# A change to a kernel

A Trainium2 kernel in raw Bass. Each change is traced through the code before it is run; then its result is given, and at the end why.

## The inputs

From the reference program:

~~~python
D_MODEL = 1024
BATCH = 1
SEQ = 128
DEPTH = 2
DEC_BATCH = 1
DEC_SEQ = 512
PAST_LEN = 128
GRID_W = 64
EPS = 1e-6
CONV_W = 512
CONV_K = 3
GLA_HEADS = 4
GLA_DK = 128
GLA_DV = 128
GLA_QK_W = GLA_HEADS * GLA_DK
GLA_W = GLA_HEADS * GLA_DV
GLA_RANK = 16
GLA_TAU = 16.0
GLA_CHUNK = 64
ATT_HEADS = 8
ATT_KV_HEADS = 2
ATT_GROUP = ATT_HEADS // ATT_KV_HEADS
HEAD_DIM = 64
ATT_W = ATT_HEADS * HEAD_DIM
KV_W = ATT_KV_HEADS * HEAD_DIM
WINDOW = 128
BLOCK = 128
ROPE_THETA = 10000.0
N_BRANCH = 3
BRANCH_W = 512
N_EXPERT_GROUPS = 4
EXPERTS_PER_GROUP = 4
N_EXPERTS = N_EXPERT_GROUPS * EXPERTS_PER_GROUP
TOP_K = 2
D_EXPERT = 256
SPLITS = (CONV_W, CONV_W, CONV_W, GLA_QK_W, GLA_QK_W, GLA_W, GLA_W, GLA_RANK, GLA_RANK, ATT_W, KV_W, KV_W, D_MODEL, D_MODEL, D_MODEL)
N_IN = sum(SPLITS)
NEG_INF = -1e30
kernel_name = "hybrid_diffusion_prefix_step"
_drawn_inputs = setup_inputs
def setup_inputs(seed: int = 0) -> dict:
    key = jax.random.key(seed)
    ks = jax.random.split(key, 27)
    D = D_MODEL
    def nrm(i, shape, scale):
        return jax.random.normal(ks[i], shape, jnp.float32) * scale
    return {
        "x_prompt": nrm(0, (BATCH, SEQ, D), 1.0),
        "x_sample": nrm(1, (DEC_BATCH, DEC_SEQ, D), 1.0),
        "state_gla": nrm(2, (DEC_BATCH, DEPTH, 2, GLA_HEADS, GLA_DK, GLA_DV), 0.5),
        "cache_k": nrm(3, (DEC_BATCH, DEPTH, PAST_LEN, ATT_KV_HEADS, HEAD_DIM), 1.0),
        "cache_v": nrm(4, (DEC_BATCH, DEPTH, PAST_LEN, ATT_KV_HEADS, HEAD_DIM), 1.0),
        "c": nrm(5, (DEC_BATCH, D), 1.0),
        "c_ctx": nrm(6, (D,), 1.0),
        "w_ada": nrm(7, (DEPTH, D, 6 * D), 0.5 * D ** -0.5),
        "b_ada": nrm(8, (DEPTH, 6 * D), 0.02),
        "norm1_g": 1.0 + nrm(9, (DEPTH, D), 0.02),
        "norm2_g": 1.0 + nrm(10, (DEPTH, D), 0.02),
        "w_in": nrm(11, (DEPTH, D, N_IN), D ** -0.5),
        "conv_w": nrm(12, (DEPTH, CONV_K, CONV_W), CONV_K ** -0.5),
        "gla_w_gate": nrm(13, (DEPTH, 2, GLA_RANK, GLA_QK_W), GLA_RANK ** -0.5),
        "gla_b_gate": 1.0 + nrm(14, (DEPTH, 2, GLA_QK_W), 0.5),
        "gla_norm_g": 1.0 + nrm(15, (DEPTH, GLA_W), 0.02),
        "attn_sink": nrm(16, (DEPTH, ATT_HEADS), 0.5),
        "w_branch": nrm(17, (DEPTH, N_BRANCH, BRANCH_W, D), BRANCH_W ** -0.5),
        "w_out": nrm(18, (DEPTH, D, D), D ** -0.5),
        "w_route_group": nrm(19, (DEPTH, D, N_EXPERT_GROUPS), D ** -0.5),
        "b_route_group": nrm(20, (DEPTH, N_EXPERT_GROUPS), 0.01),
        "w_route_expert": nrm(21, (DEPTH, D, N_EXPERTS), D ** -0.5),
        "b_route_expert": nrm(22, (DEPTH, N_EXPERTS), 0.01),
        "w_exp_gate": nrm(23, (DEPTH, N_EXPERTS, D, D_EXPERT), D ** -0.5),
        "w_exp_up": nrm(24, (DEPTH, N_EXPERTS, D, D_EXPERT), D ** -0.5),
        "w_exp_down": nrm(25, (DEPTH, N_EXPERTS, D_EXPERT, D), D_EXPERT ** -0.5),
        "final_norm_g": 1.0 + nrm(26, (D,), 0.02),
    }
def setup_inputs(seed=0):
    import zlib
    import numpy as np
    out = dict(_drawn_inputs(seed))
    spreads = {}
    factors = {'state_gla': 8.0,
     'cache_k': 3.459,
     'cache_v': 3.142,
     'norm2_g': 3.519,
     'gla_norm_g': 5.393,
     'attn_sink': 8.0,
     'b_route_group': 8.0,
     'b_route_expert': 8.0,
     'final_norm_g': 2.796}
    for name, (base, spread) in spreads.items():
        noise = np.random.default_rng([zlib.crc32(name.encode()), seed]).standard_normal(out[name].shape)
        drawn = base * np.exp(spread * noise) if base else spread * noise
        out[name] = jnp.asarray(drawn.astype(out[name].dtype))
    for name, factor in factors.items():
        out[name] = (out[name] * factor).astype(out[name].dtype)
    return out
~~~

## The kernel

This version passes the check below. Parts that the changes do not touch are left out, as marked.

~~~python
from contextlib import ExitStack
import numpy as np
import concourse.bass as bass
import concourse.mybir as mybir
F32 = mybir.dt.float32
F32R = mybir.dt.float32r
I32 = mybir.dt.int32
BF16 = mybir.dt.bfloat16
U32 = mybir.dt.uint32
ALU = mybir.AluOpType
ACT = mybir.ActivationFunctionType
AX = mybir.AxisListType
P = 128
DEPTH, D = 2, 1024
KC = D // P
SAMPLE, PROMPT = 512, 128
TOK = SAMPLE + PROMPT
TILES = TOK // P
PT = TILES - 1
# ... lines 20 to 22 left out
HEADS, DK, DV, CHUNK = 4, 128, 128, 64
# ... lines 24 to 29 left out
NG, EPG = 4, 4
NE = NG * EPG
FE = 256
SLOTS = P
BIG = 1e30
SET = 1
# ... lines 36 to 38 left out
ADA_BLOCKS = 6
ADA_PAIRS = ADA_BLOCKS // 2
# ... lines 41 to 89 left out
SLOT, LANDED, BEFORE = {}, {}, {}
# ... lines 91 to 102 left out
NEXT_V = 4
ROUND_UNITS = NE // 2 * EXU + NEXT_V
# ... lines 105 to 111 stand in the diff
for _name, _n in (("cos", SAMPLE), ("sin", SAMPLE), ("tri", P), ("ones", P), ("sel", 2 * P)):
    CONST[_name] = (_at, _n)
    _at += _n
CONST_COLS = _at
def shape_constants():
    t = np.zeros((P, CONST_COLS), np.float32)
    def put(name, v):
        a, n = CONST[name]
        t[:, a:a + n] = v
    r = np.arange(P)
    put("ident", np.eye(P))
    rot = np.zeros((P, P))
    half = HD // 4
    for m in range(P):
        rot[(m + half) if m % (2 * half) < half else (m - half), m] = -1.0 if m % (2 * half) < half else 1.0
# ... lines 127 to 132 stand in the diff
    strip[:, 0:P] = np.where(r[None, :] >= r[:, None], 0.0, -BIG)
    strip[:, 3 * P:] = np.where(r[None, :] <= r[:, None], 0.0, -BIG)
    put("strip", strip)
    s, c = (r % CHUNK)[:, None], np.arange(CHUNK)[None, :]
    put("fwd", s <= c)
    put("bwd", s >= c)
    put("prio", np.arange(NG, 0, -1)[None, :])
    put("base", (np.arange(NE) * SLOTS)[None, :])
    put("tokid", np.stack([np.broadcast_to(r[:, None], (P, TILES)), np.broadcast_to(P * np.arange(TILES), (P, TILES))], -1).reshape(P, 2 * TILES))
# ... lines 142 to 151 left out
def ds(a, n):
    return bass.ds(a, n)
def build(nc, a, out_yp, out_ys, out_st, out_ck, out_cv):
    with ExitStack() as ctx:
        ctx.enter_context(nc.allow_non_contiguous_dma(reason="small vectors, one element per partition"))
        sems = []
        def sem(name):
            sems.append(ctx.enter_context(nc.semaphore(name)))
            return sems[-1]
# ... lines 161 to 163 left out
        base = [(nc.sbuf_base + 63) // 64 * 64]
        def at(name, shape, dt, offset):
            return nc.alloc_sbuf_tensor_at(name, shape, dt, offset=offset)
# ... lines 167 to 170 left out
        def own(name, shape, dt=F32):
            return at(name, shape, dt, room((2 if dt == BF16 else 4) * int(np.prod(shape[1:]))))
        ROW = 4 * TOK
        o_ht = room(2 * KC * ROW)
# ... lines 175 to 178 left out
        raw = own("raw", [P, RAW, 1024])
        w_hi = own("w_hi", [P, SPL, 1024], F32R)
        w_lo = own("w_lo", [P, SPL, 1024], F32R)
        con = own("con", [P, CONST_RES])
        condT = own("condT", [P, KC, 2])
        conv_w = own("conv_w", [P, CONV_W // P, CONV_K])
# ... lines 185 to 191 stand in the diff
        tok_b = own("tok_b", [P, TILES, 2], BF16)
        info = own("info", [P, 2 * DEPTH + 2], I32)
        assert base[0] <= nc.sbuf_usable_end, (base[0], nc.sbuf_usable_end)
        def C(name):
            c, n = CONST[name]
            return con[:, c:c + n]
        ident, rot, iota, strip = (C(n) for n in ("ident", "rot", "iota", "strip"))
        tri_in = at("tri_in", [P, 2 * P], F32, o_ht)
        sel = at("sel", [P, 2, P], F32, o_ht + 8 * P)
# ... lines 201 to 210 left out
        gt = at("gt", [P, 2, D], F32, o_yhi + 8 * ROW)
# ... lines 212 to 220 left out
        otmp = at("otmp", [P, 2, 512], F32, o_ht + 8192)
# ... lines 222 to 258 left out
        assert tv_end + KCOLS * 4 + 4096 + 4 * ROW <= o_w + 16 * ROW
        sg = at("sg", [P, 2, TOK], F32, o_m)
# ... lines 261 to 266 stand in the diff
        xT_hi = at("xT_hi", [P, 2, KC, SLOTS], F32R, o_w)
        xT_lo = at("xT_lo", [P, 2, KC, SLOTS], F32R, o_w + 8192)
# ... lines 269 to 274 left out
        def rt(name, shape, dt=F32):
            o = _rt[0]
# ... lines 277 to 283 stand in the diff
        goh = rt("goh", [P, TILES, NG])
# ... lines 285 to 297 stand in the diff
        E1 = rt("E1", [P, TILES, NE])
        E2 = rt("E2", [P, TILES, NE])
        Em = rt("Em", [P, TILES, NE], BF16)
        rkm = rt("rkm", [P, TILES, NE])
        rpos = rt("rpos", [P, TILES, NE])
        rtmp = rt("rtmp", [P, TILES, NE])
        posf = rt("posf", [P, 2, TILES])
        rsel = rt("rsel", [P, 2, TILES])
        bsel = rt("bsel", [P, 2, TILES])
# ... lines 307 to 310 left out
        cmax = rt("cmax", [P, 1])
        cge = rt("cge", [P, 4])
        cr = rt("cr", [P, 1])
        crf = rt("crf", [P, 2])
# ... lines 315 to 320 left out
        ps = ctx.enter_context(nc.psum_tensor("ps", [P, 8, 512], F32))
# ... lines 322 to 333 left out
        mod_d = nc.dram_tensor("mod_scratch", (2, ADA_BLOCKS, D), F32, kind="Internal").ap()
# ... lines 335 to 347 left out
        s_ada, s_mrow = sem("ada_unit_used"), sem("mod_row_ready")
# ... lines 349 to 367 left out
        s_sig, s_zm, s_z = sem("merge_gate_ready"), sem("merge_branch_taken"), sem("z_ready")
        s_sigA, s_zA = sem("conv_gate_ready"), sem("conv_branch_taken")
# ... lines 370 to 375 stand in the diff
        r_hi, r_lo, r_used = sem("expert_unit_hi"), sem("expert_unit_lo"), sem("expert_unit_used")
        r_T, r_Thi, r_Tlo = sem("rows_transposed"), sem("xT_hi_ready"), sem("xT_ready")
# ... lines 378 to 460 left out
        def _(sp):
# ... lines 462 to 469 left out
            def wait_free(item):
                if item[0] == "unit":
                    sp.wait_ge(s_split, SET + item[1] * UNITS + item[2] + 1)
                elif item[0] == "ada":
                    sp.wait_ge(s_ada, SET + (item[1] * ADA_PAIRS + item[2] // 2) * KC + item[3] + 1)
                else:
                    sp.wait_ge(s_mrow, SET + item[1] * ADA_PAIRS + item[2] + 1)
            def load_ada(item):
                _, l, b, k = item
                j = SLOT[item]
                sp.dma_start(raw_slot(j), w_ada_u[ds(l * D + k * P, P), b * D:(b + 1) * D]).then_inc(raw_landed(j), 16)
# ... lines 481 to 488 left out
            def load_small(l):
# ... lines 490 to 495 left out
                        :, l * CONV_K + j, :]).then_inc(s_lay2, 16)
# ... lines 497 to 503 stand in the diff
            def load_unit(l, u):
                what, i = ORDER[u]
                slot, landed = raw[:, unit_slot(l, u), :], s_raw[unit_slot(l, u)]
                if what in ("v", "out"):
# ... lines 508 to 510 left out
                    sp.dma_start(dst, from_[:, ds(l * KC + 2 * j, 2), col:col + 512]).then_inc(landed, 16)
                elif what == "lr":
                    dst = slot[:, 0:KC * LRW].rearrange("p (k n) -> p k n", k=KC)
                    sp.dma_start(dst[:, :, 0:2 * RANK], w_in_u[:, ds(l * KC, KC), C_LF:C_LF + 2 * RANK]).then_inc(landed, 16)
                    sp.dma_start(dst[:, :, 2 * RANK:], w_in_u[:, ds(l * KC, KC), C_LB:C_LB + RANK]).then_inc(landed, 16)
                elif what == "Q":
                    dst = slot.rearrange("p (k g n) -> p k g n", k=KC, g=KVH)
                    for g in range(KVH):
                        col = C_TQ + HEAD_OF[KVH * i + g] * HD
                        sp.dma_start(dst[:, :, g, :], w_in_u[:, ds(l * KC, KC), col:col + HD]).then_inc(landed, 16)
# ... lines 521 to 524 left out
                elif what in ("yA", "yB"):
                    dst = slot[:, 0:4 * P].rearrange("p (k n) -> p k n", k=4)
                    b = 0 if what == "yA" else 1
                    sp.dma_start(dst, w_br_u[:, ds(l * 12 + 4 * b, 4), i * P:(i + 1) * P]).then_inc(landed, 16)
                else:
# ... lines 530 to 532 left out
                    sp.dma_start(dst, w_in_u[:, ds(l * KC, KC), col:col + P]).then_inc(landed, 16)
            for l in range(DEPTH):
                if l:
                    done = rounds_before(sp, l)
                for i, item in enumerate(ITEMS[l]):
# ... lines 538 to 542 left out
                    if l and i == 0:
                        sp.wait_ge(s_yg[1], 32 * done)
                        hold(sp)
                        for dst, b in ((modB, 0), (modA, 1)):
                            for g in range(2):
                                sp.dma_start(dst[:, g, :], mod_d[g:g + 1, b, :].broadcast_to([P, D])).then_inc(s_modl, 16)
# ... lines 549 to 560 left out
                sp.wait_ge(s_info, SET + l + 1)
# ... lines 562 to 564 left out
                if l + 1 < DEPTH:
                    sp.wait_ge(s_mrow, SET + (l + 1) * ADA_PAIRS + 1)
# ... lines 567 to 570 left out
                with sp.Fori(0, now) as r:
# ... lines 572 to 574 left out
                    def load(turn, j, e, q):
                        sp.wait_ge(r_lo, SET + g + turn * EXU + j + 1)
                        dst = raw_slot(j % EXU)
                        if q < 4:
                            c = (l * NE + e) * KC + 2 * q
                            dst = dst.rearrange("p (k i f) -> p k i f", k=2, i=2)
                            sp.dma_start(dst[:, :, 0, :], w_eg_u[:, ds(c, 2), :]).then_inc(s_rawx[j % EXU], 16)
                            sp.dma_start(dst[:, :, 1, :], w_eu_u[:, ds(c, 2), :]).then_inc(s_rawx[j % EXU], 16)
                        else:
                            c = (l * NE + e) * 2 + q - 4
                            sp.dma_start(dst[:, 0:512], w_ed_u[ds(c * P, P), 0:512]).then_inc(s_rawx[j % EXU], 16)
                            sp.dma_start(dst[:, 512:], w_ed_u[ds(c * P, P), 512:D]).then_inc(s_rawx[j % EXU], 16)
# ... lines 587 to 593 left out
                    def epilogue():
                        for q in (4, 5):
                            load(NE // 2 - 1, 6 + q, NE - 1, q)
                        for j in range(NEXT_V):
                            sp.wait_ge(r_lo, SET + g + NE // 2 * EXU + j + 1)
                            if l + 1 < DEPTH:
                                for kk in range(2):
                                    sp.dma_start(raw[:, j, 512 * kk:512 * kk + 512].rearrange("p (k n) -> p k n", k=1),
                                                 w_in_u[:, ds((l + 1) * KC + 2 * j + kk, 1), C_GV:C_GV + 512]).then_inc(s_rawx[j], 16)
# ... lines 603 to 607 left out
            sp.dma_start(gt[:, 0, :], a["final_norm_g"].rearrange("(o d) -> o d", o=1).broadcast_to([P, D])).then_inc(s_fg, 16)
# ... lines 609 to 612 left out
            sp.wait_ge(s_out, SET + 16 * (TILES + 2 * DEPTH))
            sp.wait_ge(s_sto, SET + 16 * 2 * HEADS * DEPTH)
# ... lines 615 to 620 stand in the diff
                n = u_cols(u)
                pool.wait_ge(s_raw[slot], unit_landed(l, u))
# ... lines 623 to 628 left out
                nc.gpsimd.tensor_tensor(lo[:, 0:n], raw[:, slot, 0:n], hi[:, 0:n].bitcast(F32),
                                        ALU.subtract).then_inc(s_split, 1)
            for l in range(DEPTH):
# ... lines 632 to 638 left out
                pool.wait_ge(s_info, SET + l + 1)
# ... lines 640 to 669 left out
        def _(act):
# ... lines 671 to 684 left out
            def store_mod(l, p):
                act.wait_ge(s_mrow, SET + l * ADA_PAIRS + p + 1)
                rows_ = mod_d.rearrange("g b (c n) -> g (b c) n", c=2)
                for g in range(2):
                    act.dma_start(rows_[g, 4 * p:4 * p + 4, :], mrow[g:P:32, :]).then_inc(s_mst, 16)
            def load_mod(dst, b, loaded):
                for g in range(2):
                    act.dma_start(dst[:, g, :], mod_d[g:g + 1, b, :].broadcast_to([P, D])).then_inc(loaded, 16)
            act.drain()
            for l in range(DEPTH):
                if l == 0:
                    for t in range(TILES):
                        act.wait_ge(s_x0[int(t >= 2)], SET + (32 if t < 2 else 48))
                        root(t, s_sd)
                        if t == 0:
                            act.wait_ge(s_bc, SET + 1)
                            nc.scalar.copy(modA[:, 0, :], pair(1, D)).then_inc(s_modc, 1)
                        elif t == 1:
                            act.wait_ge(s_bc, SET + 2)
                            nc.scalar.copy(modB[:, 1, :], pair(2, D)).then_inc(s_modc, 1)
                            nc.scalar.copy(modA[:, 1, :], pair(3, D)).then_inc(s_modc, 1)
# ... lines 706 to 712 left out
                def copy_v(t):
# ... lines 714 to 717 left out
                    nc.scalar.copy(v_sb[:, :, t, :], ps[:, t % PT, :].rearrange("p (h n) -> p h n", h=HEADS)).then_inc(s_v, 1)
                for t in range(TILES):
                    act.wait_ge(s_hps, SET + l * 2 * TILES + t + 1)
                    nc.scalar.copy(hT_hi[:, :, t * P:(t + 1) * P], pair(2 + t % 2, 1024).rearrange("p (k n) -> p k n", k=KC)).then_inc(s_hhi, 1)
                    if t:
                        copy_v(t - 1)
                    if t == 2:
                        for d in range(2):
                            act.dma_start(w_gate[2 * RANK * d:2 * RANK * d + RANK, :], a["gla_w_gate"].rearrange(
                                "l d r n -> (l d r) n")[ds(l * 2 * RANK + d * RANK, RANK), :]).then_inc(s_lay2, 16)
# ... lines 728 to 822 left out
                nc.scalar.copy(in_two(qraw[:, :]), two(3)).then_inc(s_kraw, 1)
# ... lines 824 to 828 left out
                nc.scalar.copy(kout[:, :], ps[:, 5, P:2 * P]).then_inc(s_kc, 1)
                act.wait_ge(s_kc, SET + l + 1)
                act.dma_start(out_ck[0, ds(l, 1)].rearrange("l p k d -> p (l k d)"), kout[:, :]).then_inc(s_out, 16)
                def q_chunk(c):
# ... lines 833 to 837 left out
                    nc.scalar.copy(in_two(qraw[:, :]), two(3)).then_inc(s_kraw, 1)
# ... lines 839 to 841 left out
                    nc.scalar.copy(qT[:, c % 2, SAMPLE:], qraw[:, SAMPLE:]).then_inc(s_qc, 1)
# ... lines 843 to 861 left out
                def probs_copy(p, b):
                    act.wait_ge(s_pt, SET + (l * PAIRS + p) * TILES + b + 1)
                    cols = ktiles(b) * P
                    nc.scalar.copy(pT[:, :, 0:cols], ps[:, 2:4, 0:cols]).then_inc(s_pte, 1)
# ... lines 866 to 907 left out
                load_mod(gt, 2, s_gtl)
                load_mod(modB, 3, s_modl)
                store_mod(l, 2)
                act.wait_ge(s_mst, SET + 32 * (l * ADA_PAIRS + 2))
                load_mod(modA, 4, s_modl)
# ... lines 913 to 929 stand in the diff
                if l + 1 < DEPTH:
                    store_mod(l + 1, 0)
                    act.wait_ge(s_mst, SET + 32 * (l + 1) * ADA_PAIRS)
                act.wait_ge(s_info, SET + l + 1)
# ... lines 934 to 936 left out
                with act.Fori(0, now) as r:
                    act.wait_ge(r_added[TILES - 1], SET + done + r)
                    g = done + r
                    def half(turn, j):
                        act.wait_ge(s_rawx[j % EXU], expert_landed(g, turn, j))
                        act.wait_ge(r_used, SET + g * ROUND_UNITS + turn * EXU + j + 1)
                        nc.scalar.copy(w_hi[:, j % SPL, :], raw_slot(j % EXU)).then_inc(r_hi, 1)
                    def turned_rows(turn, e):
                        act.wait_ge(r_T, SET + g * NE + turn * 2 + e + 1)
                        nc.scalar.copy(xT_hi[:, e % 2, :, :], pair(0, 1024).rearrange("p (k n) -> p k n", k=KC)).then_inc(r_Thi, 1)
# ... lines 947 to 949 left out
                    def result(turn, e):
                        act.wait_ge(r_used, SET + SPL + g * ROUND_UNITS + turn * EXU + (10 + 6 * e if e < 1 else EXU))
                        act.wait_ge(r_ys[e % 2], SET + (g * (NE // 2) + turn + e // 2) * 16)
                        nc.scalar.copy(yo[:, e % 2, :], pair(1, 1024)).then_inc(r_yo, 1)
                        act.wait_ge(r_yo, SET + g * NE + turn * 2 + e + 1)
                        act.dma_start(ye_d[ds((turn * 2 + e) * SLOTS, SLOTS), :], yo[:, e % 2, :]).then_inc(r_ys[e % 2], 16)
# ... lines 956 to 972 left out
                    def epilogue():
# ... lines 974 to 977 left out
                        for j in range(NEXT_V):
                            if l + 1 < DEPTH:
# ... lines 980 to 982 left out
                                nc.scalar.copy(hi_of(ring_of(j)), raw_slot(j)).then_inc(r_hi, 1)
# ... lines 984 to 996 left out
        def _(dve):
# ... lines 998 to 1000 left out
            gl = lambda t: 0 if t < PT else 1
            def norm_tile(l, which, t):
# ... lines 1003 to 1008 left out
                V.tensor_tensor(hbuf[:, t % 2, :], hbuf[:, t % 2, :], modB[:, gl(t), :], ALU.add).then_inc(s_h, 1)
# ... lines 1010 to 1012 left out
            V.tensor_copy(tok_b[:, :, :], C("tokid").rearrange("p (t i) -> p t i", i=2))
# ... lines 1014 to 1016 left out
            for l in range(DEPTH):
                def hT_low(t):
                    dve.wait_ge(s_hhi, SET + l * TILES + t + 1)
                    V.tensor_tensor(hT_lo[:, :, t * P:(t + 1) * P], pair(2 + t % 2, 1024).rearrange("p (k n) -> p k n", k=KC),
                                    hT_hi[:, :, t * P:(t + 1) * P].bitcast(F32), ALU.subtract).then_inc(s_hT, 1)
                def add_rows(l, p):
# ... lines 1023 to 1033 left out
                    ins.then_inc(s_mrow, 1)
# ... lines 1035 to 1182 left out
                def rope(j, dst):
# ... lines 1184 to 1189 left out
                    V.tensor_tensor(dst, rt1[:, :], rt2[:, :], ALU.add).then_inc(s_rope, 1)
# ... lines 1191 to 1217 left out
                def take_y(c):
# ... lines 1219 to 1225 left out
                    V.tensor_tensor(yT_lo[:, 8 + c, SAMPLE:], ps[:, 4, 0:P], yT_hi[:, 8 + c, SAMPLE:].bitcast(F32), ALU.subtract).then_inc(s_yc, 1)
# ... lines 1227 to 1249 left out
                for n in range(KC):
# ... lines 1251 to 1257 left out
                    V.tensor_tensor(zacc[:, :], zacc[:, :], zA[:, :], ALU.add).then_inc(s_zAu, 1)
# ... lines 1259 to 1266 left out
                    V.tensor_tensor(zT_lo[:, n, :], zacc[:, :], zT_hi[:, n, :].bitcast(F32), ALU.subtract).then_inc(s_z, 1)
                    if n % (KC // 2) == KC // 2 - 1:
                        add_rows(l, 1 + n // (KC // 2))
                for hf in range(2):
                    for t in range(TILES):
                        c0 = 512 * hf
                        dve.drain()
                        if hf == 0 and t == 0:
                            dve.wait_ge(s_xload, SET + 32 + 16 * l)
                            dve.wait_ge(s_gtl, SET + 64 * l + 32)
                        if t < PT:
# ... lines 1278 to 1284 stand in the diff
                            dve.wait_ge(s_sd, SET + (l * 2 + 1) * TILES + t + 1)
                            V.reciprocal(rstd[:, t:t + 1], sd[:, t:t + 1])
                            dve.drain()
                            if t == 0:
# ... lines 1289 to 1363 stand in the diff
                hold(dve)
                with dve.Fori(0, now) as r:
                    def slots(e0, e1):
                        dve.wait_ge(r_idx, SET + (done + r) * NE + e1)
                        V.tensor_reduce(stok[:, e0:e1], ps[:, 4 if e1 <= EARLY else 5, 2 * e0:2 * e1].rearrange("p (e i) -> p e i", i=2), AX.X, ALU.add)
                        dve.drain()
                        V.tensor_copy(sidx[:, e0:e1], stok[:, e0:e1]).then_inc(r_slots, 1)
                    for e in range(NE):
# ... lines 1372 to 1375 left out
                        V.tensor_tensor(onehot[:, e % ONEHOTS, :, :], iota.rearrange("p (o s) -> p o s", o=1).broadcast_to([P, TILES, SLOTS]),
                                        rkm[:, :, e:e + 1].broadcast_to([P, TILES, SLOTS]), ALU.is_equal).then_inc(r_oh, 1)
# ... lines 1378 to 1389 left out
                    V.tensor_tensor(wsel[:, 1, :], inr[:, 1, :], wt2[:, :, 0], ALU.mult).then_inc(r_slots, 1)
                    dve.drain()
                    g = done + r
                    def low(turn, j):
                        dve.wait_ge(r_hi, SET + g * ROUND_UNITS + turn * EXU + j + 1)
                        V.tensor_tensor(w_lo[:, j % SPL, :], raw_slot(j % EXU), w_hi[:, j % SPL, :].bitcast(F32), ALU.subtract).then_inc(r_lo, 1)
                    def turned_rows(turn, e):
                        dve.drain()
                        dve.wait_ge(r_Thi, SET + g * NE + turn * 2 + e + 1)
                        V.tensor_tensor(xT_lo[:, e % 2, :, :], pair(0, 1024).rearrange("p (k n) -> p k n", k=KC),
                                        xT_hi[:, e % 2, :, :].bitcast(F32), ALU.subtract).then_inc(r_Tlo, 1)
# ... lines 1401 to 1404 left out
                    def turned_hidden(turn, e):
# ... lines 1406 to 1410 left out
                        V.tensor_tensor(hidT_lo[:, e % 2, :, :], src, hidT_hi[:, e % 2, :, :].bitcast(F32), ALU.subtract).then_inc(r_hT, 1)
# ... lines 1412 to 1427 left out
                    def epilogue():
# ... lines 1429 to 1431 left out
                        for j in range(NEXT_V):
                            if l + 1 < DEPTH:
                                dve.wait_ge(r_hi, SET + g * ROUND_UNITS + NE // 2 * EXU + j + 1)
                                V.tensor_tensor(lo_of(ring_of(j)), raw_slot(j), hi_of(ring_of(j)).bitcast(F32), ALU.subtract).then_inc(r_lo, 1)
# ... lines 1436 to 1440 left out
                    for t in range(TILES):
# ... lines 1442 to 1447 left out
                        V.tensor_tensor(x[:, t, :], x[:, t, :], yg[:, t, 0, :], ALU.add).then_inc(r_added[t], 1)
# ... lines 1449 to 1451 left out
            for t in range(TILES):
# ... lines 1453 to 1457 left out
                V.scalar_tensor_tensor(x[:, t, :], x[:, t, :], rstd[:, t:t + 1], gt[:, 0, :], ALU.mult, ALU.mult).then_inc(s_fy, 1)
        @block.tensor
        def _(pe):
            pe.sem_inc(r_used, SPL)
            set_semaphores(pe, 4)
            mm = nc.tensor.matmul
# ... lines 1464 to 1476 left out
            def tokens(l, what, n, act_pair, bank, tile_done=None):
# ... lines 1478 to 1480 left out
                for kk in range(2):
                    k = 2 * j + kk
                    cols = slice(512 * kk, 512 * kk + 512)
                    for t in range(TILES):
                        for i, (w, h) in enumerate(passes(ring)):
                            ins = mm(ps[:, bank(t), :], act_pair[h][:, k, t * P:(t + 1) * P], w[:, cols],
                                     start=(k == 0 and i == 0), stop=(k == KC - 1 and i == 2))
                        if tile_done is not None and k == KC - 1 and t < PT:
                            ins.then_inc(tile_done, 1)
# ... lines 1490 to 1496 stand in the diff
                for c in range(4):
                    rows_ = raw_slot(SLOT["ada", l, 2 * p + c // 2, k])[:, 512 * (c % 2):512 * (c % 2) + 512]
                    ins = mm(ps[32 * c:32 * c + 2, ada_bank(l, p), :], condT[:, k, :], rows_, start=(k == 0), stop=(k == KC - 1))
                ins.then_inc(s_ada, 1)
            hT, yT, zT = (hT_hi, hT_lo), (yT_hi, yT_lo), (zT_hi, zT_lo)
# ... lines 1502 to 1506 left out
            for l in range(DEPTH):
                if l:
                    pe.wait_ge(s_info, SET + l)
                    before = rounds_before(pe, l)
                    pe.wait_ge(r_yo, SET + before * NE)
                if l == 0:
                    for k in range(KC):
                        ada_quad(0, 0, k)
                    pe.wait_ge(s_mrow, SET + 1)
# ... lines 1516 to 1773 left out
                for j in range(4):
                    tokens(l, "out", j, zT, lambda t: t, s_out_tile)
# ... lines 1776 to 1783 stand in the diff
                            pe.wait_ge(s_split, SET + l * UNITS + u + 1)
# ... lines 1785 to 1791 stand in the diff
                    else:
                        ins.then_inc(s_used, 4)
                def turn_h2(t):
                    pe.wait_ge(s_h, SET + (l * 2 + 1) * TILES + t + 1)
                    if t == 0:
                        pe.wait_ge(s_x1, SET + l * 2 * TILES + TILES)
                    if t >= 2:
                        pe.wait_ge(s_h2T, SET + l * TILES + t - 1)
                    for k in range(KC):
                        ins = tr(psf[:, 1024 * (t % 2) + k * P:1024 * (t % 2) + (k + 1) * P], hbuf[:, t % 2, k * P:(k + 1) * P], ident)
# ... lines 1802 to 1824 stand in the diff
                    for i in range(min(t + 1, TILES)):
                        ins = mm(ps[:, 6, t * NE:(t + 1) * NE], tri_b[:, 0:P] if i == t else tri_b[:, P:], Em[:, i, :], start=(i == 0), stop=(i == min(t, TILES - 1)))
                ins.then_inc(s_rk, 1)
                pe.wait_ge(s_info, SET + l + 1)
# ... lines 1829 to 1903 left out
    ins = {n: nc.dram_tensor(f"in_{n}", v.shape, F32, kind="ExternalInput").ap() for n, v in arrays.items()}
# ... lines 1905 to 1908 left out
~~~

## The check

Each version is built for the chip and then run in the instruction-level simulator with its race detector on. The run must end, and the outputs must be finite and agree with the reference within bounds. A version can fail by a data race, a semaphore race, a deadlock, NaN or inf, wrong values, a read of memory that it has not written, or a refusal by the build. The simulator fills memory that was never written with NaN and refuses most reads of bytes that still belong to an earlier tile. The race detector takes semaphore waits and drains, with what follows from them, as order. Queue order serves between TensorE's matmuls and transposes, except in the row-tile case below; on another engine it does not order a compute instruction's write after an earlier compute instruction's read, whatever the distance. It also counts as data races, when nothing orders them, two engines on one PSUM bank and 32-partition quadrant, reads included; two matmuls from different row tiles of one tiling mode into one bank and quadrant; and two Pool instructions in which different Q7 cores both read or both write the same 16 partitions, the cores being counted from each operand's start partition. A wait on an engine's compute instruction covers its earlier compute instructions. Most reads of SBUF or PSUM bytes last written under another tensor's name are refused, padding included.

## Change 1, to the kernel above

~~~diff
--- before.py
+++ after.py
@@ -105,7 +105,7 @@
 CONST = {}
 _at = 0
 for _name, _n in (("ident", P), ("rot", P), ("iota", P), ("strip", 4 * P), ("fwd", CHUNK),
-                  ("bwd", CHUNK), ("prio", NG), ("base", NE), ("tokid", 2 * TILES), ("cst", 2), ("thr", 4)):
+                  ("bwd", CHUNK), ("prio", NG), ("base", NE), ("tokid", 2 * TILES), ("cst", 2), ("thr", 4), ("fold", NG + NE)):
     CONST[_name] = (_at, _n)
     _at += _n
 CONST_RES = _at
@@ -127,6 +127,7 @@
     put("rot", rot)
     put("tri", (r[:, None] < r[None, :]).astype(np.float32))
     put("ones", 1.0)
+    put("fold", (r % 32)[:, None] == np.arange(NG + NE)[None, :])
     put("sel", np.repeat((r % 32)[:, None] == np.arange(2)[None, :], P, 1))
     put("iota", r[None, :])
     strip = np.zeros((P, 4 * P))
@@ -185,7 +186,7 @@
         b_gate = own("b_gate", [P, 2, HEADS])
         g_norm = own("g_norm", [P, HEADS])
         sink = own("sink", [P, AH])
-        w_rt = own("w_rt", [P, KC, NG + NE])
+        w_rt = own("w_rt", [P, KC, 32])
         b_rt = own("b_rt", [P, NG + NE])
         small = own("small", [P, 88])
         tri_b = own("tri_b", [P, 2 * P], BF16)
@@ -261,6 +262,7 @@
         zacc = at("zacc", [P, TOK], F32, o_m + 2 * ROW)
         zA = at("zA", [P, TOK], F32, o_m + 4 * ROW)
         h2T = at("h2T", [P, 2, KC, P], F32, o_ht)
+        lgT = at("lgT", [P, TILES, P], F32, o_ht + 12288)
         xg = at("xg", [P, 2, D], F32, o_ht + 8192)
         yg = at("yg", [P, TILES, 2, D], F32, o_ht)
         onehot = at("onehot", [P, ONEHOTS, TILES, SLOTS], BF16, o_ht + 16384)
@@ -277,7 +279,8 @@
             _rt[0] += (4 * int(np.prod(shape[1:])) + 31) // 32 * 32
             assert _rt[0] <= o_m + 3 * ROW
             return at(name, shape, dt, o)
-        lgt = rt("lgt", [P, TILES, NG + NE])
+        lgg = rt("lgg", [P, TILES, NG])
+        lge = rt("lge", [P, TILES * NG, EPG])
         gmax = rt("gmax", [P, TILES, 1])
         geq = rt("geq", [P, TILES, NG])
         gpk = rt("gpk", [P, TILES, NG])
@@ -285,13 +288,14 @@
         gex = rt("gex", [P, TILES, NG])
         gsum = rt("gsum", [P, TILES, 1])
         pgrp = rt("pgrp", [P, TILES, 1])
-        lsel4 = rt("lsel4", [P, TILES, EPG, NG])
-        lsel = rt("lsel", [P, TILES, EPG])
-        lsel2 = rt("lsel2", [P, TILES, EPG])
-        m1 = rt("m1", [P, TILES, 1])
-        m2 = rt("m2", [P, TILES, 1])
-        oh1 = rt("oh1", [P, TILES, EPG])
-        oh2 = rt("oh2", [P, TILES, EPG])
+        lrest = rt("lrest", [P, TILES * NG, EPG])
+        eeq = rt("eeq", [P, TILES * NG, EPG])
+        epk = rt("epk", [P, TILES * NG, EPG])
+        etop = rt("etop", [P, TILES * NG, 1])
+        m1 = rt("m1", [P, TILES * NG, 1])
+        m2 = rt("m2", [P, TILES * NG, 1])
+        oh1 = rt("oh1", [P, TILES * NG, EPG])
+        oh2 = rt("oh2", [P, TILES * NG, EPG])
         e21 = rt("e21", [P, TILES, 1])
         wt1 = rt("wt1", [P, TILES, 1])
         wt2 = rt("wt2", [P, TILES, 1])
@@ -370,6 +374,7 @@
         s_zAs, s_zAl, s_zAu = sem("conv_branch_stored"), sem("conv_branch_loaded"), sem("conv_branch_added")
         s_h2s = [sem(f"h2_stored{i}") for i in range(2)]
         s_x1, s_h2T, s_rl = sem("x_mixed"), sem("h2T_copied"), sem("router_logits")
+        s_lt, s_ltc = sem("logit_parts"), sem("logit_parts_copied")
         s_gx, s_gxe, s_rM, s_rk, s_info = sem("router_shifted"), sem("router_exps"), sem("routes_ready"), sem("ranks_ready"), sem("rounds_known")
         r_oh, r_idx, r_slots = sem("onehot_ready"), sem("slot_step_done"), sem("slots_ready")
         r_xg = [gather_sem(f"slot_rows_loaded{i}") for i in range(2)]
@@ -497,7 +502,7 @@
                 sp.dma_start(sink[:, :], a["attn_sink"][ds(l, 1), :].broadcast_to([P, AH])).then_inc(s_lay2, 16)
                 sp.dma_start(w_rt[:, :, 0:NG], a["w_route_group"].rearrange("l (k p) n -> p (l k) n", p=P)[
                     :, ds(l * KC, KC), :]).then_inc(s_lay2, 16)
-                sp.dma_start(w_rt[:, :, NG:], a["w_route_expert"].rearrange("l (k p) n -> p (l k) n", p=P)[
+                sp.dma_start(w_rt[:, :, NG:NG + NE], a["w_route_expert"].rearrange("l (k p) n -> p (l k) n", p=P)[
                     :, ds(l * KC, KC), :]).then_inc(s_lay2, 16)
                 sp.dma_start(b_rt[:, 0:NG], a["b_route_group"][ds(l, 1), :].broadcast_to([P, NG])).then_inc(s_lay2, 16)
                 sp.dma_start(b_rt[:, NG:], a["b_route_expert"][ds(l, 1), :].broadcast_to([P, NE])).then_inc(s_lay2, 16)
@@ -615,6 +620,8 @@
         @block.gpsimd
         def _(pool):
             set_semaphores(pool, 1)
+            nc.gpsimd.memset(w_rt[:, :, NG + NE:], 0.0)
+            pool.drain()
             nc.gpsimd.memset(info[:, :], 0).then_inc(s_init, 1)
             def split(l, u):
                 slot, hi, lo = unit_slot(l, u), hi_of(ring_of(u)), lo_of(ring_of(u))
@@ -913,17 +920,27 @@
                 def copy_h2(t):
                     act.wait_ge(s_hps, SET + (l * 2 + 1) * TILES + t + 1)
                     if t >= 2:
-                        act.wait_ge(s_rl, SET + l * TILES + t - 1)
+                        act.wait_ge(s_lt, SET + l * TILES + t - 1)
                     nc.scalar.copy(h2T[:, t % 2, :, :], pair(t % 2, 1024).rearrange("p (k n) -> p k n", k=KC)).then_inc(s_h2T, 1)
+                def copy_logits(t):
+                    act.wait_ge(s_lt, SET + l * TILES + t + 1)
+                    nc.scalar.copy(lgT[:, t, :], ps[:, 4, 0:P]).then_inc(s_ltc, 1)
                 for t in range(TILES):
                     act.wait_ge(s_x1, SET + l * 2 * TILES + TILES + t + 1)
                     root(t, s_sd)
-                    if t:
-                        copy_h2(t - 1)
+                    if t >= 2:
+                        copy_h2(t - 2)
+                    if t >= 3:
+                        copy_logits(t - 3)
+                    if t == PT:
+                        copy_h2(PT - 1)
                     act.wait_ge(s_h, SET + (l * 2 + 1) * TILES + t + 1)
                     act.dma_start(h2_d[t * P:(t + 1) * P, :], hbuf[:, t % 2, :]).then_inc(s_h2s[t % 2], 16)
+                copy_logits(PT - 2)
+                copy_h2(PT)
+                copy_logits(PT - 1)
+                copy_logits(PT)
                 load_mod(gt, 5, s_gtl)
-                copy_h2(PT)
                 act.wait_ge(s_gx, SET + l + 1)
                 A(gex[:, :, :], gex[:, :, :], ACT.Exp)
                 A(e21[:, :, :], e21[:, :, :], ACT.Exp).then_inc(s_gxe, 1)
@@ -1278,7 +1295,7 @@
                             dve.wait_ge(s_out_tile, SET + (l * 2 + hf) * PT + t + 1)
                         else:
                             dve.wait_ge(s_used, SET + l * UNITS + U_OUT + 4 * (hf + 1))
-                        V.tensor_tensor(otmp[:, t % 2, :], ps[:, 5 + t % 3 if hf else t, :], gt[:, gl(t), c0:c0 + 512], ALU.mult)
+                        V.tensor_tensor(otmp[:, t % 2, :], ps[:, 5 + t % 2 if hf else t, :], gt[:, gl(t), c0:c0 + 512], ALU.mult)
                         dve.drain()
                         V.tensor_tensor(x[:, t, c0:c0 + 512], x[:, t, c0:c0 + 512], otmp[:, t % 2, :], ALU.add).then_inc(s_x1, 1)
                         if hf:
@@ -1289,75 +1306,84 @@
                                 dve.wait_ge(s_modl, SET + 16 * 8 * l + 64)
                             norm_tile(l, 1, t)
                 dve.wait_ge(s_rl, SET + (l + 1) * TILES)
-                V.tensor_tensor(lgt[:, :, :], ps[:, 4, 0:TILES * 32].rearrange("p (t n) -> p t n", n=32)[:, :, 0:NG + NE],
-                                b_rt[:, :].rearrange("p (o n) -> p o n", o=1).broadcast_to([P, TILES, NG + NE]), ALU.add)
-                dve.drain()
-                lg = lgt[:, :, 0:NG]
+                lgps = ps[:, 6, 0:TILES * 32].rearrange("p (t n) -> p t n", n=32)
                 def bc(ap, n):
-                    return ap.broadcast_to([P, TILES, n])
+                    return ap.broadcast_to([P, ap.shape[1], n])
                 def tt(o, i0, i1, op):
                     V.tensor_tensor(o, i0, i1, op)
                     dve.drain()
-                def first_best(oh, scores_, mx, eq, pk, top):
-                    V.tensor_reduce(mx[:, :, 0], scores_, AX.X, ALU.max)
-                    dve.drain()
-                    tt(eq[:, :, :], scores_, bc(mx[:, :, :], NG), ALU.is_equal)
-                    tt(pk[:, :, :], eq[:, :, :], C("prio").rearrange("p (o n) -> p o n", o=1).broadcast_to([P, TILES, NG]), ALU.mult)
-                    V.tensor_reduce(top[:, :, 0], pk[:, :, :], AX.X, ALU.max)
-                    dve.drain()
-                    tt(oh[:, :, :], pk[:, :, :], bc(top[:, :, :], NG), ALU.is_equal)
-                first_best(goh, lg, gmax, geq, gpk, gsum)
-                tt(gex[:, :, :], lg, bc(gmax[:, :, :], NG), ALU.subtract)
-                le = lgt[:, :, NG:].rearrange("p t (g j) -> p t j g", g=NG)
-                for t in range(TILES):
-                    V.tensor_tensor(lsel4[:, t, :, :], le[:, t, :, :], goh[:, t, :].rearrange("p (o g) -> p o g", o=1).broadcast_to([P, EPG, NG]), ALU.mult)
-                dve.drain()
-                V.tensor_reduce(lsel[:, :, :], lsel4[:, :, :, :], AX.X, ALU.add)
-                dve.drain()
-                first_best(oh1, lsel[:, :, :], m1, geq, gpk, gsum)
-                V.scalar_tensor_tensor(lsel2[:, :, :], oh1[:, :, :], -BIG, lsel[:, :, :], ALU.mult, ALU.add)
-                dve.drain()
-                first_best(oh2, lsel2[:, :, :], m2, geq, gpk, gsum)
-                V.tensor_tensor(e21[:, :, :], m2[:, :, :], m1[:, :, :], ALU.subtract).then_inc(s_gx, 1)
-                dve.wait_ge(s_gxe, SET + l + 1)
-                V.tensor_reduce(gsum[:, :, 0], gex[:, :, :], AX.X, ALU.add)
-                V.tensor_scalar(wt1[:, :, :], e21[:, :, :], 1.0, None, ALU.add)
-                dve.drain()
-                V.reciprocal(pgrp[:, :, :], gsum[:, :, :])
-                V.reciprocal(wt2[:, :, :], wt1[:, :, :])
-                dve.drain()
-                tt(wt1[:, :, :], pgrp[:, :, :], wt2[:, :, :], ALU.mult)
-                tt(wt2[:, :, :], wt1[:, :, :], e21[:, :, :], ALU.mult)
-                for t in range(TILES):
-                    for oh, Ek in ((oh1, E1), (oh2, E2)):
-                        V.tensor_tensor(Ek[:, t, :].rearrange("p (g j) -> p g j", g=NG), goh[:, t, :].rearrange("p (g o) -> p g o", o=1).broadcast_to([P, NG, EPG]),
-                                        oh[:, t, :].rearrange("p (o j) -> p o j", o=1).broadcast_to([P, NG, EPG]), ALU.mult)
-                dve.drain()
+                def per_row(ap, rows_):
+                    return ap.rearrange("p (o n) -> p o n", o=1).broadcast_to([P, rows_, ap.shape[1]])
+                V.tensor_tensor(lgg[:, :, :], lgps[:, :, 0:NG], per_row(b_rt[:, 0:NG], TILES), ALU.add)
+                V.tensor_tensor(lge[:, :, :].rearrange("p (t g) j -> p t (g j)", g=NG), lgps[:, :, NG:NG + NE], per_row(b_rt[:, NG:], TILES), ALU.add)
+                dve.drain()
+                goh_ = goh[:, :, :].rearrange("p t (g o) -> p (t g) o", o=1)
+                prio_t, prio_e = per_row(C("prio"), TILES), per_row(C("prio"), TILES * NG)
+                V.tensor_reduce(gmax[:, :, 0], lgg[:, :, :], AX.X, ALU.max)
+                V.tensor_reduce(m1[:, :, 0], lge[:, :, :], AX.X, ALU.max)
+                dve.drain()
+                V.tensor_tensor(geq[:, :, :], lgg[:, :, :], bc(gmax[:, :, :], NG), ALU.is_equal)
+                V.tensor_tensor(eeq[:, :, :], lge[:, :, :], bc(m1[:, :, :], EPG), ALU.is_equal)
+                dve.drain()
+                V.tensor_tensor(gpk[:, :, :], geq[:, :, :], prio_t, ALU.mult)
+                V.tensor_tensor(epk[:, :, :], eeq[:, :, :], prio_e, ALU.mult)
+                dve.drain()
+                V.tensor_reduce(gsum[:, :, 0], gpk[:, :, :], AX.X, ALU.max)
+                V.tensor_reduce(etop[:, :, 0], epk[:, :, :], AX.X, ALU.max)
+                dve.drain()
+                V.tensor_tensor(goh[:, :, :], gpk[:, :, :], bc(gsum[:, :, :], NG), ALU.is_equal)
+                V.tensor_tensor(oh1[:, :, :], epk[:, :, :], bc(etop[:, :, :], EPG), ALU.is_equal)
+                dve.drain()
+                V.scalar_tensor_tensor(lrest[:, :, :], oh1[:, :, :], -BIG, lge[:, :, :], ALU.mult, ALU.add)
+                V.tensor_tensor(E1[:, :, :].rearrange("p t (g j) -> p (t g) j", g=NG), oh1[:, :, :], bc(goh_, EPG), ALU.mult)
+                V.tensor_tensor(gex[:, :, :], lgg[:, :, :], bc(gmax[:, :, :], NG), ALU.subtract)
+                dve.drain()
+                V.tensor_reduce(m2[:, :, 0], lrest[:, :, :], AX.X, ALU.max)
+                dve.drain()
+                tt(eeq[:, :, :], lrest[:, :, :], bc(m2[:, :, :], EPG), ALU.is_equal)
+                tt(epk[:, :, :], eeq[:, :, :], prio_e, ALU.mult)
+                V.tensor_reduce(etop[:, :, 0], epk[:, :, :], AX.X, ALU.max)
+                dve.drain()
+                tt(oh2[:, :, :], epk[:, :, :], bc(etop[:, :, :], EPG), ALU.is_equal)
+                tt(E2[:, :, :].rearrange("p t (g j) -> p (t g) j", g=NG), oh2[:, :, :], bc(goh_, EPG), ALU.mult)
                 V.tensor_tensor(Em[:, :, :], E1[:, :, :], E2[:, :, :], ALU.add).then_inc(s_rM, 1)
+                tt(m2[:, :, :], m2[:, :, :], m1[:, :, :], ALU.subtract)
+                tt(m2[:, :, :], m2[:, :, :], goh_, ALU.mult)
+                V.tensor_reduce(e21[:, :, 0], m2[:, :, 0].rearrange("p (t g) -> p t g", g=NG), AX.X, ALU.add).then_inc(s_gx, 1)
                 if l + 1 < DEPTH:
                     add_rows(l + 1, 0)
                 dve.wait_ge(s_rk, SET + l + 1)
                 rk = ps[:, 6, 0:TILES * NE].rearrange("p (t e) -> p t e", e=NE)
+                V.tensor_reduce(cmax[:, :], ps[:, 6, TILES * NE:TILES * NE + NE], AX.X, ALU.max)
                 V.scalar_tensor_tensor(rkm[:, :, :], rk, 1.0, Em[:, :, :], ALU.add, ALU.mult)
-                V.tensor_reduce(cmax[:, :], ps[:, 6, TILES * NE:TILES * NE + NE], AX.X, ALU.max)
-                dve.drain()
+                dve.drain()
+                V.tensor_tensor(cge[:, :], cmax[:, :].broadcast_to([P, 4]), C("thr"), ALU.is_gt)
                 V.tensor_scalar(rkm[:, :, :], rkm[:, :, :], -1.0, None, ALU.add)
-                V.tensor_tensor(cge[:, :], cmax[:, :].broadcast_to([P, 4]), C("thr"), ALU.is_gt)
+                dve.drain()
+                V.tensor_reduce(cr[:, :], cge[:, :], AX.X, ALU.add)
+                V.tensor_copy(crf[:, 0:1], info[:, ds(l * 2, 1)])
+                dve.drain()
+                V.tensor_scalar(cr[:, :], cr[:, :], 1.0, None, ALU.add)
+                dve.drain()
+                V.tensor_copy(info[:, ds(l * 2 + 1, 1)], cr[:, :])
+                V.tensor_tensor(crf[:, 1:2], crf[:, 0:1], cr[:, :], ALU.add)
+                dve.drain()
+                V.tensor_copy(info[:, ds(l * 2 + 2, 1)], crf[:, 1:2]).then_inc(s_info, 1)
                 for k, Ek in enumerate((E1, E2)):
                     tt(rtmp[:, :, :], rk, Ek[:, :, :], ALU.mult)
                     V.tensor_reduce(rsel[:, k, :], rtmp[:, :, :], AX.X, ALU.add)
                     tt(rpos[:, :, :], C("base").rearrange("p (o e) -> p o e", o=1).broadcast_to([P, TILES, NE]), Ek[:, :, :], ALU.mult)
                     V.tensor_reduce(bsel[:, k, :], rpos[:, :, :], AX.X, ALU.add)
                     dve.drain()
-                V.tensor_reduce(cr[:, :], cge[:, :], AX.X, ALU.add)
-                V.tensor_copy(crf[:, 0:1], info[:, ds(l * 2, 1)])
-                dve.drain()
-                V.tensor_scalar(cr[:, :], cr[:, :], 1.0, None, ALU.add)
-                dve.drain()
-                V.tensor_copy(info[:, ds(l * 2 + 1, 1)], cr[:, :])
-                V.tensor_tensor(crf[:, 1:2], crf[:, 0:1], cr[:, :], ALU.add)
-                dve.drain()
-                V.tensor_copy(info[:, ds(l * 2 + 2, 1)], crf[:, 1:2]).then_inc(s_info, 1)
+                dve.wait_ge(s_gxe, SET + l + 1)
+                V.tensor_reduce(gsum[:, :, 0], gex[:, :, :], AX.X, ALU.add)
+                V.tensor_scalar(wt1[:, :, :], e21[:, :, :], 1.0, None, ALU.add)
+                dve.drain()
+                V.reciprocal(pgrp[:, :, :], gsum[:, :, :])
+                V.reciprocal(wt2[:, :, :], wt1[:, :, :])
+                dve.drain()
+                tt(wt1[:, :, :], pgrp[:, :, :], wt2[:, :, :], ALU.mult)
+                tt(wt2[:, :, :], wt1[:, :, :], e21[:, :, :], ALU.mult)
                 dve.wait_ge(s_info, SET + l + 1)
                 done = rounds_before(dve, l)
                 now = rounds_now(dve, l)
@@ -1490,7 +1516,7 @@
                 ins.then_inc(s_used, 1)
             def ada_quad(l, p, k):
                 if l and p == 0 and k == 0:
-                    pe.wait_ge(s_x1, SET + (l - 1) * 2 * TILES + TILES + 3)
+                    pe.wait_ge(s_mrow, SET + (l - 1) * ADA_PAIRS + 3)
                 for i in range(2):
                     item = ("ada", l, 2 * p + i, k)
                     pe.wait_ge(raw_landed(SLOT[item]), SET + LANDED[item])
@@ -1776,8 +1802,8 @@
                 def out_tile(t):
                     if t == 1:
                         pe.wait_ge(s_mrow, SET + l * ADA_PAIRS + 3)
-                    if t >= 3:
-                        pe.wait_ge(s_x1, SET + l * 2 * TILES + TILES + t - 2)
+                    if t >= 2:
+                        pe.wait_ge(s_x1, SET + l * 2 * TILES + TILES + t - 1)
                     for i in range(4):
                         u = UNITS - 4 + i
                         if t == 0:
@@ -1785,7 +1811,7 @@
                         j = ORDER[u][1] - 4
                         for kk in range(2):
                             for q, (w, h) in enumerate(passes(ring_of(u))):
-                                ins = mm(ps[:, 5 + t % 3, :], zT[h][:, 2 * j + kk, t * P:(t + 1) * P], w[:, 512 * kk:512 * kk + 512],
+                                ins = mm(ps[:, 5 + t % 2, :], zT[h][:, 2 * j + kk, t * P:(t + 1) * P], w[:, 512 * kk:512 * kk + 512],
                                          start=(i == 0 and kk == 0 and q == 0), stop=(i == 3 and kk == 1 and q == 2))
                     if t < PT:
                         ins.then_inc(s_out_tile, 1)
@@ -1802,23 +1828,36 @@
                     ins.then_inc(s_hps, 1)
                 def route(t):
                     pe.wait_ge(s_h2T, SET + l * TILES + t + 1)
+                    if t:
+                        pe.wait_ge(s_ltc, SET + l * TILES + t)
                     for k in range(KC):
-                        ins = mm(ps[:, 4, t * 32:t * 32 + NG + NE], h2T[:, t % 2, k, :], w_rt[:, k, :], start=(k == 0), stop=(k == KC - 1))
-                    ins.then_inc(s_rl, 1)
+                        c = k % 4
+                        ins = mm(ps[32 * c:32 * c + 32, 4, 0:P], w_rt[:, k, :], h2T[:, t % 2, k, :], start=(k < 4), stop=(k >= 4))
+                    ins.then_inc(s_lt, 1)
+                def fold(t):
+                    pe.wait_ge(s_ltc, SET + l * TILES + t + 1)
+                    if t == 0:
+                        pe.wait_ge(s_x1, SET + (l + 1) * 2 * TILES)
+                    mm(ps[:, 6, t * 32:t * 32 + NG + NE], lgT[:, t, :], C("fold"), start=True, stop=True).then_inc(s_rl, 1)
                 for t in range(TILES):
                     out_tile(t)
-                    if t >= 1:
-                        turn_h2(t - 1)
                     if t >= 2:
-                        route(t - 2)
+                        turn_h2(t - 2)
+                    if t >= 3:
+                        route(t - 3)
+                turn_h2(PT - 1)
+                route(PT - 2)
                 if l + 1 < DEPTH:
-                    for k in range(KC // 2):
+                    for k in range(3):
                         ada_quad(l + 1, 0, k)
                 route(PT - 1)
+                for t in range(PT):
+                    fold(t)
                 turn_h2(PT)
                 route(PT)
+                fold(PT)
                 if l + 1 < DEPTH:
-                    for k in range(KC // 2, KC):
+                    for k in range(3, KC):
                         ada_quad(l + 1, 0, k)
                 pe.wait_ge(s_rM, SET + l + 1)
                 for t in range(TILES + 1):
~~~

### Trace

1. Hunks in order.
- `CONST` gains `fold` (20 columns) inside the resident part, filled by `put("fold", ...)`.
- `w_rt` goes from 20 to 32 columns per k; Pool zeroes columns 20 to 31; the expert DMA writes `NG:NG + NE`.
- `lgT` [P, 5, 128] is placed at `o_ht + 12288`.
- The `rt` list changes: `lgg`, `lge`, `lrest`, `eeq`, `epk`, `etop` arrive, `m1`, `m2`, `oh1`, `oh2` become 20 rows, and `lgt`, `lsel4`, `lsel`, `lsel2` leave.
- Semaphores `s_lt` and `s_ltc` are new.
- ACT: `copy_h2` waits on `s_lt`; `copy_logits` is new; the loop and its tail are reordered.
- DVE: output banks become `5 + t % 2`; the routing arithmetic is rewritten, reads bank 6, and publishes `s_info` earlier.
- PE: `ada_quad` waits on `s_mrow`; `out_tile` uses two banks; `route` becomes four column tiles in bank 4; `fold` is new in bank 6; the tail is reordered.

2. Constants and `w_rt`. `fold[r, n]` is 1 where `r % 32 == n`, shape 128 by 20, which matches `NG + NE`. The growth is 80 bytes for `con` and 8 × 12 × 4 = 384 bytes for `w_rt`. Could PE read the zero columns unordered? Pool does the memset first, and its later `s_split` increments are awaited by PE (`pe.wait_ge(s_split, ...)`) before `out_tile`. A wait on Pool's instruction covers earlier ones, so this closes. The DMA bytes are disjoint from the memset's.

3. `lgT` space. It occupies `o_ht` + 12288 to + 14848. `h2T` ends at + 8192 and `otmp` at + 12288, so there is no overlap with buffers live in this phase. `xg` and `yg` overlap it, but they belong to the rounds. ACT writes every byte of slot t before `fold(t)` reads it.

4. `rt` space. Removed or replaced tiles total 1184 bytes with padding, and their replacements 2304, so growth is 1120 bytes. The starting offset is left out, so the `o_m + 3 * ROW` assertion cannot be totalled.

5. `route` operands. The matmul `mm(ps[32 * c:32 * c + 32, 4, 0:P], w_rt[:, k, :], h2T[:, t % 2, k, :], ...)` gives 32 partitions by 128 columns per c, k = c starting and k = c + 4 finishing. Do the four `start` flags destroy one another? The Trainium skill's PSUM page says a first matmul clears the bank only over the quadrants it writes, and the four groups are in four quadrants. Different column tiles may share a bank. The sums survive.

6. `fold` arithmetic. `lgT[:, t, :]` is K = 128 (c, n) by M = 128 tokens; times `fold` it sums the four partials per logit into [token, 20]. Bank 6 was last an output bank for t = 1 and 3. `fold(0)` waits `s_x1 >= SET + (l + 1) * 2 * TILES`, all ten DVE updates, so that read is over. DVE waits five `s_rl` increments, one per fold, which agrees.

7. Output banks. `out_tile(2)` reuses bank 5 and waits `s_x1` at TILES + 1, so tile 0 has been read. `out_tile(4)` waits TILES + 3, tile 2. Both agree with the two-bank rotation. Bank 7 is no longer an output bank, which suits the altered `ada_quad` wait; `ada_bank` itself is left out.

8. Now the ACT and PE handshakes, layer 0, counts relative to the layer's base, TILES = 5 and PT = 4. ACT in the loop:
- t = 0, 1: root, then the h2 DMA.
- t = 2: `copy_h2(0)`.
- t = 3: `copy_h2(1)`, `copy_logits(0)`.
- t = 4: `copy_h2(2)`, `copy_logits(1)`, `copy_h2(3)`.
- Tail: `copy_logits(2)`, `copy_h2(4)`, `copy_logits(3)`, `copy_logits(4)`.

PE:
- t = 2: `out_tile(2)`, `turn_h2(0)`.
- t = 3: `out_tile(3)`, `turn_h2(1)`, `route(0)`.
- t = 4: `out_tile(4)`, `turn_h2(2)`, `route(1)`.
- Tail: `turn_h2(3)`, `route(2)`, three `ada_quad`s, `route(3)`, `fold(0)` to `fold(3)`, `turn_h2(4)`, `route(4)`, `fold(4)`.

9. Does the loop part progress? `route(0)` needs `s_h2T` 1, given at ACT t = 2. ACT t = 3 then takes `s_lt` 1 and raises `s_ltc` to 1. `out_tile(4)` needs only tile 2's update. `turn_h2(2)` needs `s_h2T` 1. `route(1)` needs `s_h2T` 2 and `s_ltc` 1, both present. At ACT t = 4, `copy_h2(2)` needs `s_lt` 1, `copy_logits(1)` needs 2, `copy_h2(3)` needs `s_lt` 2 and `turn_h2(3)`, which PE reaches with `s_h2T` 2. On these printed waits, the loop ends with `s_ltc` = 2.

10. Tail. `route(2)` needs `s_h2T` 3 and `s_ltc` 2: satisfied. ACT's `copy_logits(2)` takes `s_lt` 3 and makes `s_ltc` 3. `route(3)` needs `s_h2T` 4 and `s_ltc` 3: satisfied. `fold(0)`, `fold(1)` and `fold(2)` need 1, 2 and 3. `fold(3)` runs `pe.wait_ge(s_ltc, SET + l * TILES + t + 1)` with t = 3, so it needs 4. Who supplies the fourth increment? Only `copy_logits(3)`, written as `copy_logits(PT - 1)`, and ACT's line before it is `copy_h2(PT)`. That call begins `act.wait_ge(s_hps, SET + (l * 2 + 1) * TILES + t + 1)` with t = 4, hence the fifth turn of this norm. Its increment is the `ins.then_inc(s_hps, 1)` of `turn_h2(PT)`, which PE issues after `fold(3)`.

11. Can anything break that ring? `s_hps` rises once per turn; the first norm supplies the first five, as the `l * 2 * TILES + t + 1` wait shows, so after `turn_h2(3)` it is 9 against the needed 10. `s_ltc` has no other incrementer in the printed lines, and it was introduced by this diff. Each queue takes its waits in order: PE stands at `fold(3)`, ACT at `copy_h2(4)`. The ring is closed on every schedule, in layer 0 already.

12. Remaining routing arithmetic, briefly. `goh_` is [P, 20, 1] and broadcasts to 4; `lge` regroups as (t g); `m2` times `goh_` reduced over g yields `e21`. Drains stand between dependent steps. Em is complete before `s_rM`, and the rank matmuls overwrite bank 6 only after `s_rM`, which follows the `lgps` reads. No earlier fault shows there.

13. Weighing. The one certain fault is the cycle PE `fold(3)` → ACT `copy_logits(3)` behind `copy_h2(4)` → PE `turn_h2(4)` behind `fold(3)`. No value reaches the router before it, and no earlier race was found. The unseen space assertion is a smaller risk. The forecast is a deadlock in layer 0's routing phase.

Verdict before the run: it deadlocks (chance of passing: 3 in 100).

### Result

The version deadlocked.

~~~text
DeadlockException: Deadlock detected!
simulate(): machine quiescent with 11 timeline(s) still parked — deadlock:
  Core 0: ACT waits for PE, PE waits for ACT.
  The program has branches, so an instruction said to be still to come may never run.
  Core 0: ACT is stuck at I-3610 (EventSemaphore, just before kernel.py:924): h_transposed (Sem148) is 10 and must be >= 11. PE I-13339 (Matmult, kernel.py:1827) would add 1, but comes 9 instructions after I-13329, where PE is stuck; 10 more instructions would add to it.
  Core 0: PE is stuck at I-13329 (Matmult, kernel.py:1841): logit_parts_copied (Sem213) is 4 and must be >= 5. ACT I-3613 (TensorCopy, kernel.py:927) would add 1, but comes 2 instructions after I-3610, where ACT is stuck; 6 more instructions would add to it.
  Core 0: SP is stuck at I-551 (DMACopy, kernel.py:485): ada_unit_used (Sem137) is 28 and must be >= 29. PE I-13357 (Matmult, kernel.py:1525) would add 1, but comes 24 instructions after I-13329, where PE is stuck; 20 more instructions would add to it.
  Core 0: DVE is stuck at I-6337 (TensorTensor, kernel.py:1317): router_logits (Sem211) is 4 and must be >= 6. PE I-13329 (Matmult, kernel.py:1841) would add 1, but PE is stuck at it; 6 more instructions would add to it.
  Core 0: PL is stuck at I-2085 (EventSemaphore, just before kernel.py:451): rounds_known (
~~~

## Trying a fix

Steps 10 and 11 found this ring. With SET = 1, `h_transposed` at 10 against 11 is their 9 against 10, and `logit_parts_copied` at 4 against 5 is their 3 against 4. SP, DVE and PL are not part of the ring. Copying tile 3's logits before `copy_h2(PT)` keeps the early folds.

~~~diff
--- before.py
+++ after.py
@@ -938,6 +938,6 @@
                     act.dma_start(h2_d[t * P:(t + 1) * P, :], hbuf[:, t % 2, :]).then_inc(s_h2s[t % 2], 16)
                 copy_logits(PT - 2)
+                copy_logits(PT - 1)
                 copy_h2(PT)
-                copy_logits(PT - 1)
                 copy_logits(PT)
                 load_mod(gt, 5, s_gtl)
~~~

`copy_logits(3)` now needs only `route(3)`, whose `s_h2T` 4 and `s_ltc` 3 are already given. Then `fold(3)`, `turn_h2(4)`, `copy_h2(4)`, `route(4)`, `copy_logits(4)` and `fold(4)` follow in turn, in both layers. No count changes. The remaining risk is a fault in the routing arithmetic, which has not yet run, or in the earlier `s_info`: `rk` is still read from bank 6 afterwards, while left-out PE lines may write there. DVE's later `r_oh` likely holds those back. Chance of passing: 82 in 100.

The patched version passed the check.

The run confirms that this order ends the ring and that the routing arithmetic and the earlier `s_info` pass the check; on a chip the patched version was not run. The patch cures the fault and adds no wait. It gives up no overlap, since PE issues `turn_h2(4)` after `fold(3)` in any case. The remark on later writes to bank 6 and on `r_oh` guessed at left-out PE lines and said so. The code shows no other place to mend.

## Why change 1 failed

The deciding rule comes from the code and the message: each engine takes its waits in issue order, so an increment queued behind a blocked wait cannot come until that wait is met. Before the change `route` waited only on `s_h2T`, and `copy_h2(PT)` only on a turn and a route that PE issued without any copied logits. A chip would hang too (not run): the Trainium skill's page on debugging hangs lists unsatisfiable semaphore waits as a cause.

The trace in hindsight. The forecast was right, and by the real cause. Step 10 decided it, pairing the wait of `fold(3)` with `copy_h2(PT)` in front of `copy_logits(PT - 1)`; step 11 closed the ring. Recounted, the 1184 and 2304 bytes of step 4 and the bank waits of step 7 hold. Step 4 left the `rt` assertion open because its start offset is left out; the build got past it, which settles that doubt. The patched version keeps the column-tiled `route` and the two-bank rotation, so the simulator accepts both; that settles nothing about the chip.

To carry over. When a change adds a handshake between two engines and reorders a loop's tail, list both queues' last trips side by side. For every wait, find its increment and the waits in front of that increment on its own queue, and follow each of those in the same way. An increment may stand behind another wait; the engines deadlock when the chain leads back to an increment that stands behind the first wait.
